# A change to a kernel

A Trainium2 kernel in raw Bass. Each change is traced through the code before it is run; then its result is given, and at the end why.

## The inputs

From the reference program:

~~~python
D_MODEL = 1024
BATCH = 1
SEQ = 256
DEPTH = 2
ATTN_HEAD_DIM = 64
ATTN_HEADS = D_MODEL // (2 * ATTN_HEAD_DIM)
ATTN_WIDTH = ATTN_HEADS * 2 * ATTN_HEAD_DIM
Q_BLOCK = 128
NUM_BUCKETS = 32
MAX_EXACT = NUM_BUCKETS // 2
MAX_DISTANCE = 128
SSD_D_INNER = 2 * D_MODEL
SSD_HEAD_DIM = 64
SSD_HEADS = SSD_D_INNER // SSD_HEAD_DIM
SSD_GROUPS = 4
SSD_D_STATE = 128
SSD_CONV = 4
SSD_CHUNK = 128
SSD_CONV_DIM = SSD_D_INNER + 2 * SSD_GROUPS * SSD_D_STATE
SSD_IN_DIM = 2 * SSD_D_INNER + 2 * SSD_GROUPS * SSD_D_STATE + SSD_HEADS
FFN_DIM = D_MODEL * 7 // 2
N_EXPERTS = 8
TOP_K = 2
NORM_EPS = 1e-6
kernel_name = "hybrid_diffattn_ssd_moe"
_drawn_inputs = setup_inputs
def setup_inputs(seed: int = 0) -> dict:
    key = jax.random.key(seed)
    ks = iter(jax.random.split(key, 40))
    n_even = (DEPTH + 1) // 2
    n_odd = DEPTH // 2
    def nrm(shape, scale):
        return jax.random.normal(next(ks), shape, jnp.float32) * scale
    def gain(shape):
        return 1.0 + nrm(shape, 0.02)
    dt0 = jnp.exp(jax.random.uniform(next(ks), (n_odd, SSD_HEADS), jnp.float32)
                  * (math.log(0.1) - math.log(0.001)) + math.log(0.001))
    dt_bias = dt0 + jnp.log(-jnp.expm1(-dt0))
    a_log = jnp.log(jax.random.uniform(next(ks), (n_odd, SSD_HEADS), jnp.float32, minval=1.0, maxval=16.0))
    return {
        "x": nrm((BATCH, SEQ, D_MODEL), 1.0),
        "rel_bias": nrm((NUM_BUCKETS, ATTN_HEADS), 0.5),
        "norm_mix": gain((DEPTH, D_MODEL)),
        "norm_ffn": gain((DEPTH, D_MODEL)),
        "attn_w_in": nrm((n_even, D_MODEL, 3 * ATTN_WIDTH), D_MODEL ** -0.5),
        "attn_q_gain": gain((n_even, ATTN_HEAD_DIM)),
        "attn_k_gain": gain((n_even, ATTN_HEAD_DIM)),
        "attn_lambda": nrm((n_even, 4, ATTN_HEAD_DIM), 0.1),
        "attn_subln": gain((n_even, 2 * ATTN_HEAD_DIM)),
        "attn_w_out": nrm((n_even, ATTN_WIDTH, D_MODEL), ATTN_WIDTH ** -0.5),
        "ffn_w_gate": nrm((n_even, D_MODEL, FFN_DIM), D_MODEL ** -0.5),
        "ffn_w_up": nrm((n_even, D_MODEL, FFN_DIM), D_MODEL ** -0.5),
        "ffn_w_down": nrm((n_even, FFN_DIM, D_MODEL), FFN_DIM ** -0.5),
        "ssd_w_in": nrm((n_odd, D_MODEL, SSD_IN_DIM), D_MODEL ** -0.5),
        "ssd_conv_w": nrm((n_odd, SSD_CONV, SSD_CONV_DIM), SSD_CONV ** -0.5),
        "ssd_conv_b": nrm((n_odd, SSD_CONV_DIM), 0.02),
        "ssd_dt_bias": dt_bias,
        "ssd_a_log": a_log,
        "ssd_d": gain((n_odd, SSD_HEADS)),
        "ssd_norm": gain((n_odd, SSD_D_INNER)),
        "ssd_w_out": nrm((n_odd, SSD_D_INNER, D_MODEL), SSD_D_INNER ** -0.5),
        "moe_router": nrm((n_odd, D_MODEL, N_EXPERTS), D_MODEL ** -0.5),
        "moe_w_gate": nrm((n_odd, N_EXPERTS, D_MODEL, FFN_DIM), D_MODEL ** -0.5),
        "moe_w_up": nrm((n_odd, N_EXPERTS, D_MODEL, FFN_DIM), D_MODEL ** -0.5),
        "moe_w_down": nrm((n_odd, N_EXPERTS, FFN_DIM, D_MODEL), FFN_DIM ** -0.5),
    }
def setup_inputs(seed=0):
    import zlib
    import numpy as np
    out = dict(_drawn_inputs(seed))
    spreads = {}
    factors = {}
    for name, (base, spread) in spreads.items():
        noise = np.random.default_rng([zlib.crc32(name.encode()), seed]).standard_normal(out[name].shape)
        drawn = base * np.exp(spread * noise) if base else spread * noise
        out[name] = __import__('jax').numpy.asarray(drawn.astype(out[name].dtype))
    for name, factor in factors.items():
        out[name] = (out[name] * factor).astype(out[name].dtype)
    return out
~~~

## The kernel

This version passes the check below. Parts that the changes do not touch are left out, as marked.

~~~python
import math
from contextlib import ExitStack
import numpy as np
import concourse.bass as bass
from concourse import mybir
F32 = mybir.dt.float32
F32R = mybir.dt.float32r
I32 = mybir.dt.int32
ALU = mybir.AluOpType
ACT = mybir.ActivationFunctionType
AX_X = mybir.AxisListType.X
P = 128
D = 1024
KD = D // P
T = 256
TT = T // P
HEADS = 8
HD = 64
# ... lines 19 to 21 left out
GROUPS = 4
# ... lines 23 to 46 left out
NORM_MIX, NORM_FFN, CONV_B, SSD_NORM, SUBLN, Q_GAIN, K_GAIN = 0, 16, 32, 56, 72, 73, 74
# ... lines 48 to 91 left out
class Banks:
# ... lines 93 to 95 left out
        self.at = {}
    def plan(self, name, bank, tile=None):
        self.at[name] = (bank, self.count[bank], self.fulls[bank], tile)
        self.count[bank] += 1
        self.fulls[bank] += tile is None
    def claim(self, pe, name):
        b, k = self.at[name][:2]
        if k:
            pe.wait_ge(self.free[b], k)
    def finish(self, ins, name):
        assert self.at[name][3] is None
        ins.then_inc(self.full[self.at[name][0]], 1)
# ... lines 108 to 113 left out
    def release(self, ins, name):
        ins.then_inc(self.free[self.at[name][0]], 1)
    def released(self, eng, name):
        b, k = self.at[name][:2]
        eng.wait_ge(self.free[b], k + 1)
# ... lines 119 to 144 left out
    tiles += [("ssd_b", 0), ("ssd_c", 0)] + [("ssd_x", t) for t in range(4)] + [("ssd_z", t) for t in range(4)]
    tiles += [("ssd_out", t) for t in range(4)]
# ... lines 147 to 150 left out
        tiles += [("gate", c), ("up", c)]
        if c:
            tiles.append(("down", c - 1))
    tiles.append(("down", NC_F - 1))
    return tiles
def hybrid_trunk(nc, x, rel_bias, norm_mix, norm_ffn, attn_w_in, attn_q_gain, attn_k_gain, attn_lambda,
# ... lines 157 to 166 left out
    with ExitStack() as ctx:
# ... lines 168 to 173 left out
        colB = sb("colB", [P, 80])
# ... lines 175 to 194 left out
        mem = sb("mem", [P, SLOT_AT + RING * SLOT])
        xT = mem[:, 0:HEAD].rearrange("p (k t) -> p k t", k=KD)
        sqT = mem[:, 4 * HEAD:5 * HEAD].rearrange("p (k t) -> p k t", k=KD)
        def slot_mem(s):
            return mem[:, SLOT_AT + s * SLOT:SLOT_AT + (s + 1) * SLOT]
        DENSE_SLOT = [4, 5, 6]
        EXPERT_SLOT = [3, 0, 1, 2, 4, 5, 6]
        def carve(spec, region, at, end):
            got = []
            for shape in spec:
                n = int(np.prod(shape))
                v = region[:, at:at + n]
                if len(shape) > 1:
                    names = " ".join("abc"[:len(shape)])
                    v = v.rearrange(f"p ({names}) -> p {names}", **{"abc"[i]: s for i, s in enumerate(shape)})
# ... lines 210 to 214 left out
        qT, kT, V, oT, bias, A, L, lam_in, st, sqb, rq = carve(
            [(HEADS, T), (HEADS, T), (TT, D), (HEADS, T), (HEADS, T), (2, 384), (2, 2 * 384), (4 * HD,), (2, 16),
             (2, 512), (2, 512)], *LAYER)
        hid, sg = carve([(2, 4 * T), (4, 512)], *LAYER)
        hid = hid.rearrange("p b (f t) -> p b f t", f=4)
        (xsT, BT, CT, xd, xw, Bn, cbm, stS, dec, eC, cvb, wdt, dtv, dta, da, acs, w0, alog, rg) = carve(
# ... lines 221 to 227 stand in the diff
        onehot, ubias = tables[0:BUCKETS + 1, 0:NDIST], tables[0:HEADS, 384:384 + NDIST]
        scratch = nc.dram_tensor("bias_by_distance", (HEADS, 512), F32).ap()
# ... lines 230 to 254 left out
        def C(name, n=P):
            a, b = CONSTS[name]
            return cst[0:n, a:b]
        bank = [ctx.enter_context(nc.psum_tensor(f"bank{b}", [P, 512], F32)) for b in range(8)]
# ... lines 259 to 262 left out
        def dense_tile_end(eng, tile):
            eng.wait_ge(w_used, 4 * DENSE[tile] + 4)
# ... lines 265 to 270 stand in the diff
        B.plan("rowsB", 4), B.plan("rowsA", 5), B.plan("dcol", 6), B.plan("ubias", 7)
        B.plan(("ms", 0), 6)
        for at in range(28):
            if at == BIAS_AT:
                for i in range(4):
                    B.plan(("bias", i), 4 + i % 2)
            if at in QK_MEAN_AT:
                for hf in range(2):
                    B.plan(("qk_ms", 2 * QK_MEAN_AT[at] + hf), QK_MEAN_BANK[QK_MEAN_AT[at]] + hf)
            if at in SCORES_AT:
                for m in range(2):
                    B.plan(("s", SCORES_AT[at], m), 4 + m)
# ... lines 283 to 288 left out
            if at % 4 == 0 and at < 24:
                t = at // 4
                for hf in range(2):
                    if t < 4:
                        B.plan(("qk", 2 * t + hf), 2 * (t % 2) + hf, ("attn_k" if t % 2 else "attn_q", t // 2))
                    else:
                        B.plan(("v", 2 * t - 8 + hf), 2 * (t % 2) + hf, ("attn_v", t - 4))
        for b in range(4):
            B.plan(("attn_acc", b), b, ("attn_out", 1) if b == 3 else None)
        B.plan(("ms", 1), 0)
        for c in range(NC_F):
            for hf in range(2):
                B.plan(("g", c, hf), 4 + hf, ("ffn_gate", c)), B.plan(("u", c, hf), 6 + hf, ("ffn_up", c))
# ... lines 302 to 318 stand in the diff
            B.plan(("ssd_acc", b), b, ("ssd_out", 3) if b == 3 else None)
        XNAT_BANK = {0: 5, 2: 6, 1: 7, 3: 0}
        B.plan("logits", 4)
        for i, b in XNAT_BANK.items():
            B.plan(("xnat", i), b)
        B.plan("rank", 2), B.plan("list0", 7)
        dense_uses = list(B.count)
        J = Banks(full, free, None)
        for c in range(NC_F):
            J.plan(("g", c), c % 2), J.plan(("hidT", c), 6)
        J.plan(("gather", 0), 1), J.plan(("gather", 1), 3)
        J.plan("list", 7)
# ... lines 331 to 368 left out
        taps_done = sem("taps_done")
# ... lines 370 to 381 left out
        xw_ready, arg1_ready, dec_ready, m_ready, ce_ready = (sem(n) for n in (
            "xw_ready", "arg1_ready", "dec_ready", "m_ready", "ce_ready"))
        cbm_ready = sem("cbm_ready")
        z_silu, gated, y_sq, y_rstd, y_ready = (sem(n) for n in ("z_silu", "gated", "y_sq", "y_rstd", "y_ready"))
# ... lines 386 to 425 left out
        def _(sp):
# ... lines 427 to 443 left out
            sp.dma_start(lam_in, attn_lambda.rearrange("o a d -> o (a d)").broadcast_to([P, 4 * HD])).then_inc(in_lam, 16)
# ... lines 445 to 451 left out
            def job_tiles(e, job, first):
                for m, (kind, c) in enumerate(ET):
# ... lines 454 to 458 left out
                    elif slot < 3:
                        sp.wait_ge(y_ready, GROUPS)
# ... lines 461 to 473 left out
        def _(pool):
# ... lines 475 to 490 left out
            nc.gpsimd.tensor_tensor(router[:, :, :], router[:, :, :],
                                    colB[:, NORM_FFN + KD:NORM_FFN + 2 * KD].unsqueeze(2).broadcast_to([P, KD, E]),
# ... lines 493 to 499 left out
            def scale_z(g):
                for hf in range(2):
                    B.released(pool, ("z", g, hf))
                    z_ = zr[:, 4 * g + 2 * hf:4 * g + 2 * hf + 2, :]
                    nc.gpsimd.tensor_tensor(z_, z_, rstd[:, 0:T].unsqueeze(1).broadcast_to([P, 2, T]),
# ... lines 505 to 510 stand in the diff
                nc.gpsimd.tensor_tensor(xw[:, g % 2, :].rearrange("p (h d) -> p h d", d=HD),
# ... lines 512 to 525 stand in the diff
            pool.dma_start(out[0].rearrange("(a p) n -> p a n", p=P), xnat[:, :, :]).then_inc(summed, 16)
            pool.wait_ge(token_rate, 1)
# ... lines 528 to 530 left out
            pool.wait_ge(w_used, WQ + 4 * EXPERT["gate", 2])
# ... lines 532 to 569 left out
        def _(pe):
            def mm(o, lhsT, rhs, start, stop, shared=False):
                return nc.tensor.matmul(o, lhsT, rhs, start=start, stop=stop, skip_group_check=shared)
# ... lines 573 to 603 left out
            def keep_busy(b, products, width=512, moving=cst):
                for _ in range(products):
                    mm(bank[b][:, 0:width], C("ident"), moving[:, 0:width], True, True)
            def project(tile, banks, q, fresh=None):
                if fresh and q == 0:
                    keep_busy(banks[0], 2)
                if fresh == 0 and q == 0:
                    keep_busy(banks[0], 3, 512, xin[:, 0, :])
                if fresh is not None:
                    pe.wait_ge(h_lo, 4 * fresh + q + 1)
                for j in range(2):
                    w = parts(tile, q, j)
                    k = 2 * q + j
                    for m in range(4):
                        last = three(bank[banks[m // 2]][:, (m % 2) * T:(m % 2 + 1) * T],
# ... lines 619 to 625 stand in the diff
                    act, n = row_input(tile)
                    if tile == ("ffn_down", NC_F - 1):
                        B.claim(pe, ("conv", 0))
# ... lines 629 to 634 stand in the diff
                            pe.wait_ge(o_lo, 2 * tile[1] + q // 2 + 1)
                    w = parts(tile, q, 0)
                    for m in range(KD):
                        b = m // 2
                        if first and q == 0 and m % 2 == 0:
                            B.claim(pe, (acc, b))
                        last = three(bank[b][:, (m % 2) * T:(m % 2 + 1) * T], [p[:, m * P:(m + 1) * P] for p in w],
                                     [act[:, part, q, :] for part in range(2)],
                                     first and q == 0 and m % 2 == 0, last_tile and q == 3 and m % 2 == 1)
                        if last_tile and q == 3 and m in (1, 3, 5):
                            B.finish(last, (acc, b))
                    last.then_inc(w_used, 1)
# ... lines 647 to 739 left out
            def step_products():
# ... lines 741 to 744 left out
                for tt in range(TT):
                    for k in range(KD):
                        last = mm(bank[1][:, tt * P:(tt + 1) * P], xT[:, k, tt * P:(tt + 1) * P],
                                  wdt[:, k, :].unsqueeze(1).broadcast_to([P, P // SH, SH]), k == 0, k == KD - 1)
                B.finish(last, "dt")
            def decay_products():
                B.claim(pe, "acs")
                pe.wait_ge(da_ready, 1)
                for c in range(TT):
                    mm(bank[2][:, c * SH:(c + 1) * SH], C("upto"), da[:, c, :], True, True)
                B.finish(mm(bank[2][:, 64:64 + SH], C("ones"), da[:, 0, :], True, True), "acs")
            def group_inputs(g):
                pe.wait_ge(conv_out, 4 + 2 * g + 2)
# ... lines 758 to 775 stand in the diff
                for q in range(4):
                    if t == 1 and q == 1:
                        mean_of_sum(2)
                    if t == 1 and q == 2:
                        step_products()
# ... lines 781 to 793 stand in the diff
                for half in range(2):
                    for c in range(TT):
                        B.claim(pe, ("ab", g, half, c))
                        for q in range(4):
                            h = g * HPG + 4 * half + q
                            last = mm(bank[4 + 2 * half + c][:, q * P:(q + 1) * P],
# ... lines 800 to 812 stand in the diff
                        o = bank[1 + half][HD * (q % 2):HD * (q % 2 + 1), (q // 2) * T:(q // 2 + 1) * T]
                        ch = (4 * half + q) * HD
                        mm(o[:, 0:P], xd[:, g % 2, ch:ch + HD], dec[:, 2 * half, q * P:(q + 1) * P], True, True)
                        mm(o[:, P:T], xd[:, g % 2, 512 + ch:512 + ch + HD], dec[:, 2 * half + 1, q * P:(q + 1) * P],
# ... lines 817 to 832 stand in the diff
                B.released(pe, ("ssd_acc", b))
                for k in (2 * b, 2 * b + 1):
                    for tt in range(TT):
                        last = mm(bank[4][:, tt * P:(tt + 1) * P], xT[:, k, tt * P:(tt + 1) * P],
                                  router[:, k, :].unsqueeze(1).broadcast_to([P, P // E, E]),
                                  k == 0 and tt == 0, k == KD - 1 and tt == TT - 1, True)
            B.finish(last, "logits")
            for i in XNAT_BANK:
                B.claim(pe, ("xnat", i))
                for k in range(4):
                    last = nc.tensor.transpose(bank[XNAT_BANK[i]][:, k * P:(k + 1) * P],
                                               xT[:, 4 * (i % 2) + k, (i // 2) * P:(i // 2 + 1) * P], C("ident"))
                B.finish(last, ("xnat", i))
# ... lines 846 to 955 left out
        def _(act):
# ... lines 957 to 961 left out
            def logs_and_exps():
                nc.scalar.preload_act_table_set("natural_log_exp_and_others")
# ... lines 964 to 1055 left out
            def silu_gate(c):
                for hf in range(2):
                    B.released(act, ("g", c, hf))
                    fn(sg[:, 2 * (c % 2) + hf, :], sg[:, 2 * (c % 2) + hf, :], ACT.Silu).then_inc(gate_silu_done, 1)
# ... lines 1060 to 1065 left out
            def conv_first_tap(t, halves):
                for i in halves:
# ... lines 1068 to 1070 left out
                    for j in range(2):
                        blk = conv_block(i) + j
# ... lines 1073 to 1075 left out
            def conv_silu(k):
                act.wait_ge(taps_done, k + 1)
                dest = BT if k < 2 else CT if k < 4 else xsT
                at = 2 * k - (0 if k < 2 else 4 if k < 4 else 8)
                fn(dest[:, at:at + 2, :], cvb[:, k % 2, :], ACT.Silu).then_inc(conv_out, 1)
            def ssd_decays():
# ... lines 1082 to 1085 left out
                fn(dta[:, :, :], dta[:, :, :], ACT.Ln, bias=C("one")).then_inc(sp_ln, 1)
            def core(g):
                B.ready(act, ("state", g))
                if g >= 2:
                    B.ready(act, ("y", g - 2, 1))
                B.release(nc.scalar.copy(stS[:, g % 2, :], bank[1][:, :]), ("state", g))
                for half in range(2):
                    for c in range(TT):
                        if c == 0:
                            B.released(act, ("ab", g, half, 0))
                        else:
                            act.wait_ge(arg1_ready, 2 * g + half + 1)
                        fn(dec[:, 2 * half + c, :], dec[:, 2 * half + c, :], ACT.Exp).then_inc(dec_ready, 1)
                    B.ready(act, ("ab", g, half, 1))
                    if g:
                        B.ready(act, ("y", g - 1, half))
                    B.release(fn(eC[:, half, :], bank[4 + 2 * half + 1][:, :], ACT.Exp), ("ab", g, half, 1))
# ... lines 1103 to 1107 left out
            def gate_silu(groups):
                for g in groups:
                    act.wait_ge(z_scaled, 2 * g + 2)
                    fn(zr[:, 4 * g:4 * g + 4, :], zr[:, 4 * g:4 * g + 4, :], ACT.Silu).then_inc(z_silu, 1)
            def gated_squares(groups):
                for g in groups:
                    act.wait_ge(gated, g + 1)
                    fn(zr[:, 4 * g:4 * g + 4, :], xsT[:, 4 * g:4 * g + 4, :], ACT.Square).then_inc(y_sq, 1)
            def y_rms(g):
                B.ready(act, ("y_ms", g))
                if g >= 2:
                    act.wait_ge(y_ready, g - 1)
                B.release(fn(rg[:, g % 2, :], bank[4 + g][:, 0:T], ACT.Ln, bias=C("eps")), ("y_ms", g))
                B.released(act, ("y_ms", g))
# ... lines 1122 to 1127 stand in the diff
            def constant_columns():
                for name, dest, src in (("rowsB", colB[:, 16:ROWS_B], bank[4][:, 16:ROWS_B]),
# ... lines 1130 to 1133 left out
                    B.release(nc.scalar.copy(dest, src), name)
            B.ready(act, "mix")
            B.release(nc.scalar.copy(colB[:, 0:16], bank[2][:, 0:16]), "mix")
            B.released(act, "mix")
# ... lines 1138 to 1141 left out
            for n, (kind, t) in enumerate(DT):
# ... lines 1143 to 1159 left out
                if before == ("ssd_c", 0):
                    act.wait_ge(w0_arg, 1)
                    fn(w0, w0, ACT.Exp).then_inc(w0_ready, 1)
                    conv_silu(0)
# ... lines 1164 to 1183 stand in the diff
                    squares(0)
                if before == ("attn_out", 1):
                    raw_hi(1, 2)
                    raw_hi(1, 3)
                    squares(1)
                if before == ("ffn_down", NC_F - 1):
# ... lines 1190 to 1197 stand in the diff
                if (kind, t) == ("ffn_up", 0):
                    logs_and_exps()
                    token_rms(1, T + TT)
                    silu_gate(0)
                if (kind, t) == ("ssd_c", 0):
                    logs_and_exps()
# ... lines 1204 to 1210 left out
                    fn(small[:, 22:24], small[:, 20:22], ACT.Exp).then_inc(lam_exp, 1)
                if (kind, t) == ("ffn_down", NC_F - 2):
# ... lines 1213 to 1227 stand in the diff
                    B.release(nc.scalar.copy(xnat[:, i // 2, (i % 2) * 512:(i % 2 + 1) * 512], bank[b][:, :]), ("xnat", i))
                for tt in range(TT):
                    B.released(act, ("xnat", 2 * tt))
                    B.released(act, ("xnat", 2 * tt + 1))
# ... lines 1232 to 1234 left out
                chain.link(fn(squared, squared, ACT.Ln, bias=C("eps"), scale=1.0 / D))
# ... lines 1236 to 1281 left out
                        tile_finished(act, ("gate", c), job)
# ... lines 1283 to 1286 left out
                    if tile == ("gate", 0):
# ... lines 1288 to 1304 left out
        def _(dve):
            chain = Chain(dve, dve_step)
            link = chain.link
            V_ = nc.vector
            tt_, ts_, stt = V_.tensor_tensor, V_.tensor_scalar, V_.scalar_tensor_tensor
# ... lines 1310 to 1312 left out
            def bias_and_skip_tables():
                dve.wait_ge(in_const, 16)
                dve.wait_ge(in_misc, 16 * N_MISC)
                V_.memset(relb[BUCKETS:BUCKETS + 1, :], MASKED).then_inc(relb_set, 1)
                ts_(small[0:SH, 0:16], C("pair_of", SH), small[0:SH, 16:17], None, ALU.mult).then_inc(relb_set, 1)
# ... lines 1318 to 1326 left out
            def per_token(out, src):
                return tt_(out, src, rstd[:, 0:T].unsqueeze(1).broadcast_to([P, 2, T]), ALU.mult)
            def two(v):
                return v.rearrange("p (a t) -> p a t", a=2)
# ... lines 1331 to 1392 left out
            def attention(at):
# ... lines 1394 to 1427 left out
                if at in O_SCALE_AT:
# ... lines 1429 to 1436 left out
                    V_.tensor_copy(small[:, 31:32], small[:, 24:25]).then_inc(o_ready, 1)
# ... lines 1438 to 1467 left out
            def decays():
# ... lines 1469 to 1471 left out
                stt(out=da[:, :, :], in0=dtv[:, :, :], scalar=-1.0,
                    in1=alog[:, 0, :].unsqueeze(1).broadcast_to([P, TT, SH]), op0=ALU.mult,
                    op1=ALU.mult).then_inc(da_ready, 1)
            def decay_sums():
                B.ready(dve, "acs")
                link(V_.tensor_copy(acs[:, :, :], bank[2][:, 0:TT * SH].rearrange("p (c h) -> p c h", c=TT)))
                link(tt_(w0, bank[2][:, 64:64 + SH], acs[:, 0, :], ALU.subtract))
                B.release(V_.tensor_copy(small[:, 30:31], small[:, 24:25]), "acs")
                V_.tensor_copy(small[:, 31:32], small[:, 24:25]).then_inc(w0_arg, 1)
            def conv_scale(i):
                dve.wait_ge(rstd_ready, 3)
# ... lines 1483 to 1489 stand in the diff
                    sh = 3 - tap
                    for j in range(2):
                        blk = conv_block(i) + j
                        o = cvb[:, i % 2, j * T + sh:(j + 1) * T]
                        last = stt(out=o, in0=xr[:, i % 2, j * T:(j + 1) * T - sh],
                                   scalar=colA[:, 24 * tap + blk:24 * tap + blk + 1], in1=o, op0=ALU.mult, op1=ALU.add)
                    if tap < 2:
                        link(last)
                last.then_inc(taps_done, 1)
            def core_inputs(g):
                for c in range(TT):
                    B.ready(dve, ("xn", g, c))
# ... lines 1502 to 1508 stand in the diff
                        B.ready(dve, ("cb", g))
# ... lines 1510 to 1521 stand in the diff
                        if g and c == 0:
                            B.ready(dve, ("y", g - 1, half))
                        for q in range(4):
                            h = g * HPG + 4 * half + q
                            last = ts_(dec[:, 2 * half + c, q * P:(q + 1) * P],
                                       bank[4 + 2 * half + c][:, q * P:(q + 1) * P], acs[:, c, h:h + 1], 0.0,
                                       ALU.subtract, ALU.min)
                        if c == 0:
                            B.release(last, ("ab", g, half, 0))
                        else:
                            last.then_inc(arg1_ready, 1)
                dve.wait_ge(cbm_ready, g + 1)
                for half in range(2):
                    for c in range(TT):
                        dve.wait_ge(dec_ready, 4 * g + 2 * half + c + 1)
                        o = dec[:, 2 * half + c, :].rearrange("p (h l) -> p h l", l=P)
                        tt_(o, o, cbm[:, g % 2, c * P:(c + 1) * P].unsqueeze(1).broadcast_to([P, 4, P]),
                            ALU.mult).then_inc(m_ready, 1)
            def skip(g):
                for half in range(2):
                    B.ready(dve, ("y", g, half))
                    for j in range(2):
                        blk = 4 * g + 2 * half + j
                        last = stt(out=xsT[:, blk, :], in0=xsT[:, blk, :], scalar=dcol[:, blk:blk + 1],
                                   in1=bank[1 + half][:, j * T:(j + 1) * T], op0=ALU.mult, op1=ALU.add)
                    B.release(last, ("y", g, half))
            def gate(groups):
                for g in groups:
                    dve.wait_ge(z_silu, g + 1)
                    for half in range(2):
# ... lines 1552 to 1568 stand in the diff
            split(0, 0)
            raw_lo(0, 1)
            split(0, 1)
            for n, (kind, t) in enumerate(DT):
# ... lines 1573 to 1581 left out
                if before in (("attn_out", 1), ("ffn_down", NC_F - 1)):
                    acc = "attn_acc" if before[0] == "attn_out" else "ffn_acc"
                    for b in range(3):
                        residual(acc, b)
                    raw_lo(DENSE_NORM[before], 0)
                    residual(acc, 3)
# ... lines 1588 to 1591 left out
                    hidden(before[1])
                if before == ("ffn_gate", 1):
# ... lines 1594 to 1614 stand in the diff
                split(n, 3)
                if n == 0:
                    raw_lo(0, 3)
# ... lines 1618 to 1626 stand in the diff
                    gate_scale(0)
                if before == ("ffn_up", 0):
                    hidden(0)
                if (kind, t) == ("ssd_c", 0):
                    conv_scale(0)
                    conv_scale(1)
                    conv_taps(0)
# ... lines 1634 to 1641 left out
                if (kind, t) == ("ffn_down", NC_F - 2):
                    hidden_lo(NC_F - 1)
# ... lines 1644 to 1657 stand in the diff
                hi, lo = (wsplit[:, EXPERT_BUFFER[q], part, :].rearrange("p (k n) -> p k n", n=w.shape[2])
                          for part in range(2))
                tt_(lo, quarter(w, q), hi.bitcast(F32), ALU.subtract).then_inc(w_lo, 1)
            first_lo(0)
            for b in range(4):
                residual("ssd_acc", b)
# ... lines 1664 to 1667 left out
            B.release(V_.tensor_copy(lg_, bank[4][:, 0:TT * P].rearrange("p (t e) -> p t e", e=P)[:, :, 0:E]), "logits")
            B.released(dve, "logits")
# ... lines 1670 to 1700 left out
            def pass_places():
# ... lines 1702 to 1704 left out
                V_.tensor_copy(flag[:, 1:2], flag[:, 0:1]).then_inc(flag_ready, 1)
# ... lines 1706 to 1723 left out
            def combined_weights():
# ... lines 1725 to 1731 left out
                V_.memset(this_weight, 0.0).then_inc(this_ready, 1)
                V_.tensor_copy(cj[:, :, 0:1], C("token").unsqueeze(2)).then_inc(table_ready, 1)
# ... lines 1734 to 1744 left out
            def first_list():
                B.ready(dve, "list0")
                V_.tensor_copy(this_rate, bank[7][0:SLOTS, JOBS + 1:JOBS + 2]).then_inc(rate_ready, 1)
# ... lines 1748 to 1750 left out
                V_.tensor_copy(small[:, 31:32], small[:, 24:25]).then_inc(list_ready, 1)
            def take_rate(job):
                dve.wait_ge(list_ready, job + 1)
                V_.tensor_copy(this_rate, next_rate).then_inc(rate_ready, 1)
# ... lines 1755 to 1762 left out
            def take_list(job):
# ... lines 1764 to 1766 left out
                V_.tensor_copy(this_weight, next_weight).then_inc(this_ready, 1)
            def next_list(job):
# ... lines 1769 to 1773 left out
                V_.tensor_copy(next_weight, bank[7][0:SLOTS, bass.ds(job + 2, 1)]).then_inc(free[7], 1)
                job_released(dve, "list", job)
                V_.tensor_copy(small[:, 31:32], small[:, 24:25]).then_inc(list_ready, 1)
# ... lines 1777 to 1820 left out
                    if tile == ("gate", 1):
# ... lines 1822 to 1856 left out
~~~

## The check

Each version is built for the chip and then run in the instruction-level simulator with its race detector on. The run must end, and the outputs must be finite and agree with the reference within bounds. A version can fail by a data race, a semaphore race, a deadlock, NaN or inf, wrong values, a read of memory that it has not written, or a refusal by the build. The simulator fills memory that was never written with NaN and refuses most reads of bytes that still belong to an earlier tile.

## Change 1, to the kernel above

~~~diff
--- before.py
+++ after.py
@@ -221,7 +221,7 @@
             [(16, T), (4, T), (4, T), (2, 2 * 512), (2, 512), (2, P), (2, 2 * P), (2, 512), (4, 512), (2, 512),
              (2, 512), (KD, SH), (TT, SH), (TT, SH), (TT, SH), (TT, SH), (SH,), (2, SH), (2, T)], *LAYER)
         zr = slot_mem(3).rearrange("p (b t) -> p b t", b=16)
-        xr = dec[:, 0:2, :]
+        xr = slot_mem(3)[:, 3072:4096].rearrange("p (b n) -> p b n", b=2)
         xin = slot_mem(3)[:, 0:TT * D].rearrange("p (a b) -> p a b", a=TT)
         hankel = slot_mem(3)[:, TT * D:SLOT].rearrange("p (h t) -> p h t", h=HEADS)
         AT = slot_mem(3)[:, 0:HEADS * 384].rearrange("p (h n) -> p h n", h=HEADS)
@@ -265,6 +265,7 @@
         B = Banks(full, free, dense_tile_end)
         DENSE_NORM = {("attn_out", 1): 1, ("ffn_down", NC_F - 1): 2}
         CONV_TILES = [("ssd_b", 0), ("ssd_c", 0)] + [("ssd_x", t) for t in range(4)]
+        CORE_AT = {("ssd_x", 3): 0, ("ssd_z", 0): 1, ("ssd_z", 1): 2, ("ssd_z", 2): 3}
         B.plan("mix", 2)
         for i in range(4):
             B.plan(("x", i), 4 + i)
@@ -302,17 +303,21 @@
         for b in range(4):
             B.plan(("ffn_acc", b), b, ("ffn_down", NC_F - 1) if b == 3 else None)
         B.plan(("ms", 2), 0), B.plan("dt", 1), B.plan("acs", 2)
-        for i in range(12):
+        for i in range(10):
             B.plan(("conv", i), 4 + i % 4, CONV_TILES[i // 2])
         for g in range(GROUPS):
-            B.plan(("xn", g, 0), 1), B.plan(("cb", g), 0), B.plan(("xn", g, 1), 2)
-            B.plan(("z", g, 0), 0, ("ssd_z", g)), B.plan(("z", g, 1), 3, ("ssd_z", g))
+            B.plan(("xn", g, 0), 7), B.plan(("cb", g), 6), B.plan(("xn", g, 1), 4 if g else 1)
+            if g:
+                B.plan(("z", g - 1, 0), 0, ("ssd_z", g - 1)), B.plan(("z", g - 1, 1), 3, ("ssd_z", g - 1))
+            else:
+                B.plan(("conv", 10), 0, CONV_TILES[5]), B.plan(("conv", 11), 3, CONV_TILES[5])
             B.plan(("state", g), 1)
             for half in range(2):
                 for c in range(TT):
                     B.plan(("ab", g, half, c), 4 + 2 * half + c)
             for half in range(2):
                 B.plan(("y", g, half), 1 + half)
+        B.plan(("z", 3, 0), 0, ("ssd_z", 3)), B.plan(("z", 3, 1), 3, ("ssd_z", 3))
         for g in range(GROUPS):
             B.plan(("y_ms", g), 4 + g)
         for b in range(4):
@@ -505,6 +510,8 @@
                                             ALU.mult).then_inc(z_scaled, 1)
             pool.wait_ge(w0_ready, 1)
             for g in range(GROUPS):
+                if g >= 2:
+                    scale_z(g - 2)
                 B.released(pool, ("xn", g, 0))
                 if g >= 2:
                     B.ready(pool, ("state", g - 2))
@@ -512,14 +519,13 @@
                                         xd[:, g % 2, 0:512].rearrange("p (h d) -> p h d", d=HD),
                                         w0[:, g * HPG:(g + 1) * HPG].unsqueeze(2).broadcast_to([P, HPG, HD]),
                                         ALU.mult).then_inc(xw_ready, 1)
-                if g:
-                    scale_z(g - 1)
                 for half in range(2):
                     B.released(pool, ("ab", g, half, 1))
                     nc.gpsimd.tensor_tensor(eC[:, half, :].rearrange("p (h l) -> p h l", l=P),
                                             eC[:, half, :].rearrange("p (h l) -> p h l", l=P),
                                             CT[:, g, P:T].unsqueeze(1).broadcast_to([P, 4, P]),
                                             ALU.mult).then_inc(ce_ready, 1)
+            scale_z(GROUPS - 2)
             scale_z(GROUPS - 1)
             for i in XNAT_BANK:
                 B.released(pool, ("xnat", i))
@@ -619,7 +625,7 @@
                                      [p[:, m * P:(m + 1) * P] for p in w], [h2[:, part, k, :] for part in range(2)],
                                      k == 0 and m % 2 == 0, k == KD - 1 and m % 2 == 1)
                 last.then_inc(w_used, 1)
-            def down(acc, tile, first, last_tile):
+            def down(acc, tile, first, last_tile, between=None):
                 if acc == "attn_acc":
                     act = in2[2 * tile[1]]
                 else:
@@ -629,6 +635,8 @@
                         keep_busy(4, 2)
                     pe.wait_ge(in_lo, n + 1)
                 for q in range(4):
+                    if between:
+                        between(q)
                     if acc == "attn_acc":
                         attention(24 + 4 * tile[1] + q)
                         if q % 2 == 0:
@@ -758,18 +766,16 @@
                 for c in range(TT):
                     B.claim(pe, ("xn", g, c))
                     for b in range(4):
-                        last = nc.tensor.transpose(bank[1 + c][:, b * P:(b + 1) * P],
+                        last = nc.tensor.transpose(bank[B.at["xn", g, c][0]][:, b * P:(b + 1) * P],
                                                    xsT[:, 4 * g + b, c * P:(c + 1) * P], C("ident"))
                     B.finish(last, ("xn", g, c))
                     if c == 0:
                         B.claim(pe, ("cb", g))
                         for cc in range(TT):
-                            mm(bank[0][:, cc * P:(cc + 1) * P], BT[:, g, cc * P:(cc + 1) * P],
+                            mm(bank[6][:, cc * P:(cc + 1) * P], BT[:, g, cc * P:(cc + 1) * P],
                                CT[:, g, cc * P:(cc + 1) * P], True, True)
-                        B.finish(nc.tensor.transpose(bank[0][:, T:T + P], BT[:, g, 0:P], C("ident")), ("cb", g))
-            for t, tile in enumerate(CONV_TILES):
-                if tile == CONV_TILES[-1]:
-                    group_inputs(0)
+                        B.finish(nc.tensor.transpose(bank[6][:, T:T + P], BT[:, g, 0:P], C("ident")), ("cb", g))
+            for t, tile in enumerate(CONV_TILES[:-1]):
                 banks = (4 + (2 * t) % 4, 5 + (2 * t) % 4)
                 for hf in range(2):
                     B.claim(pe, ("conv", 2 * t + hf))
@@ -781,13 +787,12 @@
                     if t == 2 and q == 0:
                         decay_products()
                     project(tile, banks, q, 2 if t == 0 else None)
-            for g in range(GROUPS):
-                if g:
-                    group_inputs(g)
+            for tile, g in CORE_AT.items():
+                group_inputs(g)
                 for hf in range(2):
-                    B.claim(pe, ("z", g, hf))
+                    B.claim(pe, ("z", g - 1, hf) if g else ("conv", 10 + hf))
                 for q in range(2):
-                    project(("ssd_z", g), (0, 3), q)
+                    project(tile, (0, 3), q)
                 B.claim(pe, ("state", g))
                 pe.wait_ge(xw_ready, g + 1)
                 B.finish(mm(bank[1][:, :], Bn[:, g % 2, :], xw[:, g % 2, :], True, True), ("state", g))
@@ -800,13 +805,11 @@
                                       da[:, c, h:h + 1].broadcast_to([P, P]), C("upto"), True, True)
                         B.finish(last, ("ab", g, half, c))
                 for q in range(2, 4):
-                    project(("ssd_z", g), (0, 3), q)
+                    project(tile, (0, 3), q)
                 B.released(pe, ("xn", g, 1))
                 B.released(pe, ("state", g))
                 for half in range(2):
                     B.claim(pe, ("y", g, half))
-                    if g == 0 and half == 0:
-                        keep_busy(1, 3)
                     pe.wait_ge(m_ready, 4 * g + 2 * half + 2)
                     pe.wait_ge(ce_ready, 2 * g + half + 1)
                     for q in range(4):
@@ -817,16 +820,27 @@
                            True, False)
                         last = mm(o[:, P:T], stS[:, g % 2, ch:ch + HD], eC[:, half, q * P:(q + 1) * P], False, True)
                     B.finish(last, ("y", g, half))
-            for g in range(GROUPS):
+            def mean_of_group(g):
                 B.claim(pe, ("y_ms", g))
-                if g == 3:
-                    keep_busy(7, 5)
                 pe.wait_ge(y_sq, g + 1)
                 for b in range(4):
                     last = mm(bank[4 + g][:, 0:T], C("mean_g"), zr[:, 4 * g + b, :], b == 0, b == 3)
                 B.finish(last, ("y_ms", g))
+            for hf in range(2):
+                B.claim(pe, ("z", 3, hf))
+            for q in range(4):
+                if q == 0:
+                    mean_of_group(0)
+                if q == 3:
+                    mean_of_group(1)
+                project(("ssd_z", 3), (0, 3), q)
+            def later_means(q):
+                if q == 1:
+                    mean_of_group(2)
+                if q == 2:
+                    mean_of_group(3)
             for g in range(GROUPS):
-                down("ssd_acc", ("ssd_out", g), g == 0, g == 3)
+                down("ssd_acc", ("ssd_out", g), g == 0, g == 3, later_means if g == 1 else None)
             pe.wait_ge(router_ready, 1)
             B.claim(pe, "logits")
             for b in range(4):
@@ -1122,6 +1136,8 @@
                 fn(rg[:, g % 2, :], rg[:, g % 2, :], ACT.Exp, scale=-0.5).then_inc(y_rstd, 1)
             def y_hi(g):
                 act.wait_ge(y_ready, g + 1)
+                if g in (1, 2):
+                    dense_tile_end(act, ("ssd_z", 3))
                 if g == 3:
                     dense_tile_end(act, ("ssd_out", 0))
                 input_hi(("ssd_out", g), xsT[:, 4 * g:4 * g + 4, :])
@@ -1164,20 +1180,21 @@
                 if before in CONV_TILES:
                     i = CONV_TILES.index(before)
                     if i:
+                        if i == 5:
+                            nc.scalar.preload_act_table(ACT.Silu)
                         conv_silu(2 * i - 1)
                         conv_first_tap(i, (2 * i, 2 * i + 1))
+                        if i == 5:
+                            logs_and_exps()
                 if before[0] == "ssd_z":
                     copy_z(before[1])
-                if before == ("ssd_z", GROUPS - 1):
-                    gate_silu([GROUPS - 1])
-                    logs_and_exps()
+                if before == ("ssd_z", 0):
+                    nc.scalar.preload_act_table(ACT.Silu)
+                    conv_silu(10)
+                if before == ("ssd_z", 2):
                     y_rms(0)
-                    gated_squares([GROUPS - 1])
-                    for g in range(1, GROUPS):
-                        y_rms(g)
-                        y_hi(g - 1)
-                if before == ("ssd_out", 0):
-                    y_hi(GROUPS - 1)
+                if before == ("ssd_z", 3):
+                    y_hi(1)
                 split(n, 3)
                 if n == 0:
                     raw_hi(0, 3)
@@ -1190,8 +1207,27 @@
                     raw_hi(2, 2)
                     raw_hi(2, 3)
                     squares(2)
+                if before == ("ssd_z", 2):
+                    gated_squares([1])
+                if before == ("ssd_z", 3):
+                    nc.scalar.preload_act_table(ACT.Silu)
+                    gate_silu([2, 3])
+                if before == ("ssd_out", 0):
+                    y_rms(2)
                 attention(4 * n + 1)
                 split(n + 1, 0)
+                if before == ("ssd_z", 0):
+                    conv_silu(11)
+                    logs_and_exps()
+                if before == ("ssd_z", 1):
+                    nc.scalar.preload_act_table(ACT.Silu)
+                    gate_silu([0, 1])
+                    logs_and_exps()
+                if before == ("ssd_z", 2):
+                    y_hi(0)
+                if before == ("ssd_out", 0):
+                    y_hi(2)
+                    y_rms(3)
                 if n == 0:
                     constant_columns()
                     token_rms(0, T + TT)
@@ -1213,15 +1249,21 @@
                     hidden_hi(NC_F - 1)
                 if (kind, t) == ("ssd_c", 0):
                     ssd_decays()
-                if before in CONV_TILES and before != ("ssd_b", 0):
+                if before in CONV_TILES[1:-1]:
                     conv_silu(2 * CONV_TILES.index(before))
-                if (kind, t) == ("ssd_z", 0):
-                    conv_silu(11)
-                if kind == "ssd_z":
-                    core(t)
-                    if t == GROUPS - 1:
-                        gate_silu(range(t))
-                        gated_squares(range(t))
+                if (kind, t) == ("ssd_x", 3):
+                    logs_and_exps()
+                if (kind, t) in CORE_AT:
+                    core(CORE_AT[kind, t])
+                if before == ("ssd_z", 1):
+                    gated_squares([0])
+                if before == ("ssd_z", 2):
+                    y_rms(1)
+                if before == ("ssd_z", 3):
+                    gated_squares([2, 3])
+                    logs_and_exps()
+                if before == ("ssd_out", 0):
+                    y_hi(3)
             def router_turns():
                 for i, b in XNAT_BANK.items():
                     B.ready(act, ("xnat", i))
@@ -1483,7 +1525,7 @@
                 B.ready(dve, ("conv", i))
                 if i >= 2:
                     dve.wait_ge(taps_done, i - 1)
-                B.release(per_token(two(xr[:, i % 2, :]), two(bank[4 + i % 4][:, :])), ("conv", i))
+                B.release(per_token(two(xr[:, i % 2, :]), two(bank[B.at["conv", i][0]][:, :])), ("conv", i))
             def conv_taps(i):
                 dve.wait_ge(conv_first, i + 1)
                 for tap in range(3):
@@ -1502,7 +1544,7 @@
                     if g >= 2 and c == 0:
                         B.ready(dve, ("y", g - 2, 1))
                     B.release(tt_(xd[:, g % 2, c * 512:(c + 1) * 512].rearrange("p (h d) -> p h d", d=HD),
-                                  bank[1 + c][:, :].rearrange("p (h d) -> p h d", d=HD),
+                                  bank[B.at["xn", g, c][0]][:, :].rearrange("p (h d) -> p h d", d=HD),
                                   dtv[:, c, g * HPG:(g + 1) * HPG].unsqueeze(2).broadcast_to([P, HPG, HD]), ALU.mult),
                               ("xn", g, c))
                     if c == 0:
@@ -1510,12 +1552,10 @@
                         if g >= 2:
                             B.ready(dve, ("state", g - 2))
                         tt_(cbm[:, g % 2, :].rearrange("p (c l) -> p c l", l=P),
-                            bank[0][:, 0:T].rearrange("p (c l) -> p c l", l=P),
+                            bank[6][:, 0:T].rearrange("p (c l) -> p c l", l=P),
                             C("upto").unsqueeze(1).broadcast_to([P, TT, P]), ALU.mult).then_inc(cbm_ready, 1)
-                        B.release(V_.tensor_copy(Bn[:, g % 2, :], bank[0][:, T:T + P]), ("cb", g))
+                        B.release(V_.tensor_copy(Bn[:, g % 2, :], bank[6][:, T:T + P]), ("cb", g))
             def core(g):
-                if g == 0:
-                    dve.wait_ge(taps_done, 12)
                 for half in range(2):
                     for c in range(TT):
                         B.ready(dve, ("ab", g, half, c))
@@ -1552,17 +1592,14 @@
                         B.released(dve, ("y", g, half))
                     tt_(xsT[:, 4 * g:4 * g + 4, :], xsT[:, 4 * g:4 * g + 4, :], zr[:, 4 * g:4 * g + 4, :],
                         ALU.mult).then_inc(gated, 1)
-            def ssd_norm_groups():
-                for g in range(GROUPS):
-                    dve.wait_ge(y_rstd, g + 1)
-                    for b in range(4):
-                        blk = 4 * g + b
-                        last = stt(out=xsT[:, blk, :], in0=xsT[:, blk, :],
-                                   scalar=colB[:, SSD_NORM + blk:SSD_NORM + blk + 1], in1=rg[:, g % 2, :],
-                                   op0=ALU.mult, op1=ALU.mult)
-                    last.then_inc(y_ready, 1)
-                    if g:
-                        y_lo(g - 1)
+            def ssd_norm(g):
+                dve.wait_ge(y_rstd, g + 1)
+                for b in range(4):
+                    blk = 4 * g + b
+                    last = stt(out=xsT[:, blk, :], in0=xsT[:, blk, :],
+                               scalar=colB[:, SSD_NORM + blk:SSD_NORM + blk + 1], in1=rg[:, g % 2, :],
+                               op0=ALU.mult, op1=ALU.mult)
+                last.then_inc(y_ready, 1)
             def y_lo(g):
                 input_lo(("ssd_out", g), xsT[:, 4 * g:4 * g + 4, :])
             raw_lo(0, 0)
@@ -1594,21 +1631,18 @@
                     hidden_lo(0)
                 if before[0] == "ffn_down" and before[1] < NC_F - 2:
                     hidden_lo(before[1] + 1)
-                if before in CONV_TILES:
+                if before in CORE_AT:
+                    skip(CORE_AT[before])
+                if before in CONV_TILES[1:-1]:
                     i = CONV_TILES.index(before)
-                    if i:
-                        conv_scale(2 * i)
-                        conv_scale(2 * i + 1)
-                        conv_taps(2 * i)
-                if before[0] == "ssd_z":
-                    skip(before[1])
-                if kind == "ssd_z" and t:
-                    core_inputs(t)
-                if before == ("ssd_z", GROUPS - 1):
-                    gate([GROUPS - 1])
-                    ssd_norm_groups()
-                if before == ("ssd_out", 0):
-                    y_lo(GROUPS - 1)
+                    conv_scale(2 * i)
+                    conv_scale(2 * i + 1)
+                if (kind, t) in CORE_AT:
+                    core_inputs(CORE_AT[kind, t])
+                if before in CONV_TILES[1:-1]:
+                    conv_taps(2 * i)
+                if before == ("ssd_z", 3):
+                    ssd_norm(1)
                 if before in (("attn_out", 1), ("ffn_down", NC_F - 1)):
                     raw_lo(DENSE_NORM[before], 2)
                 scores(4 * n + 1)
@@ -1618,9 +1652,24 @@
                     sum_squares(0)
                 if before in (("attn_out", 1), ("ffn_down", NC_F - 1)):
                     raw_lo(DENSE_NORM[before], 3)
+                if before == ("ssd_z", 0):
+                    conv_taps(11)
+                if before == ("ssd_z", 1):
+                    gate([0])
+                if before == ("ssd_z", 2):
+                    ssd_norm(0)
+                if before == ("ssd_z", 3):
+                    y_lo(1)
+                if before == ("ssd_out", 0):
+                    ssd_norm(2)
                 attention(4 * n + 1)
                 scores(4 * n + 2)
                 split(n + 1, 0)
+                if before == ("ssd_z", 2):
+                    y_lo(0)
+                if before == ("ssd_out", 0):
+                    y_lo(2)
+                    ssd_norm(3)
                 if before in (("attn_out", 1), ("ffn_down", NC_F - 1)):
                     sum_squares(DENSE_NORM[before])
                 if (kind, t) == ("ffn_up", 0):
@@ -1644,14 +1693,22 @@
                 if (kind, t) == ("ssd_c", 0):
                     decays()
                     conv_taps(1)
-                if before in CONV_TILES and before != ("ssd_b", 0):
+                if before in CONV_TILES[1:-2]:
                     conv_taps(2 * CONV_TILES.index(before) + 1)
-                if (kind, t) == CONV_TILES[-1]:
-                    core_inputs(0)
-                if kind == "ssd_z":
-                    core(t)
-                    if t == GROUPS - 1:
-                        gate(range(t))
+                if (kind, t) in CORE_AT:
+                    core(CORE_AT[kind, t])
+                if (kind, t) == ("ssd_x", 3):
+                    conv_scale(10)
+                    conv_taps(9)
+                    conv_scale(11)
+                if before == ("ssd_x", 3):
+                    conv_taps(10)
+                if before == ("ssd_z", 1):
+                    gate([1])
+                if before == ("ssd_z", 3):
+                    gate([2, 3])
+                if before == ("ssd_out", 0):
+                    y_lo(3)
             def first_lo(q):
                 w = expert_landed(dve, ET[0], 0)
                 dve.wait_ge(w_hi, WQ + q + 1)
~~~

### Trace

1. Hunks in order.
- `xr` moves from `dec[:, 0:2, :]` to slot 3 columns 3072:4096, and `CORE_AT` is new.
- Plan: conv 10/11 move to banks 0/3, xn(g,0) to 7, cb to 6, xn(g,1) to 1 or 4. z(g-1) follows the inputs of group g, with z(3) last.
- Pool: `scale_z(g - 2)` now opens trip g.
- PE: `down` gains `between`. Group inputs use the new banks. Core g runs inside tile X3, Z0, Z1 or Z2 (ssd_x 3, ssd_z 0..2). The four means spread over Z3 and O1 (ssd_out 1).
- ACT: Z3-end waits in `y_hi(1)` and `y_hi(2)`, with silu, squares and rms calls moved.
- DVE: bank lookups, the `taps_done` 12 wait removed, `ssd_norm_groups` split, calls moved.

2. `xr` shape: 4096-3072 = 1024 columns as (2, 512), matching `xr[:, i % 2, :]` and the taps' `j * T` slices. In `zr` (16 blocks of 256) the same bytes are blocks 12..15, group 3. Can `copy_z(3)` overwrite `xr` early? ACT runs it when `before` is Z3. ACT has earlier run `conv_silu(11)`, whose `act.wait_ge(taps_done, k + 1)` is 12, so every DVE tap has read `xr`. The first taps that read it precede on ACT, and each DVE tap waits for its first tap (`dve.wait_ge(conv_first, i + 1)`), so the same wait covers them. `scale_z(3)` waits for z(3,·) released. Closed.

3. Older tenants of those columns are `hankel` (2048:4096) and `xin`, both from the attention layer; AT ends at 3072. The first new write, `conv_scale(0)`, waits on `rstd_ready` 3 and on conv 0 ready, after the whole FFN. Dense weights use slots 4..6. The expert load of slot 3 is governed by left-out lines.

4. Removed wait `dve.wait_ge(taps_done, 12)`: it kept `core(0)` from writing `dec` while `xr` lay there. With `xr` elsewhere, nothing of the convolution is in `dec`. Its removal is necessary too, because `conv_taps(11)` now comes two tiles later on DVE.

5. Bank orders against PE.
- Bank 0: ms 2, conv 10, z0, z1, z2, z3, ssd_acc 0. PE: conv 10 in X3, then z(g-1) for g=1..3, then z(3), then `down`. Same.
- Bank 3: ffn_acc 3, conv 11, z halves, ssd_acc 3. Same.
- Bank 1: dt, xn(0,1), state 0, y(0,0), state 1, y(1,0). Same, as xn(g,1) for g>0 is in 4.
- Bank 2: acs, y(0,1), y(1,1), and so on.
- Bank 4: conv 0, 4, 8, ab(0,0,0), xn(1,1), ab(1,0,0), ..., y_ms 0.
- Bank 6: conv 2, 6, cb 0, ab(0,1,0), cb 1, ..., y_ms 2.
- Bank 7: conv 3, 7, xn(0,0), ab(0,1,1), xn(1,0), ..., y_ms 3.
- Bank 5: conv 1, 5, 9, the ab series, y_ms 1.

Each claim needs `free[b]` at its index, so one tenant lives at a time and the totals follow `B.count`.

6. Bank 7 is read by DVE and then ACT in ab(g,1,1). Could xn(g+1,0) overwrite DVE's read? The release is ACT's `eC` Exp, after `act.wait_ge(arg1_ready, 2 * g + half + 1)`, so DVE has finished. This orders the bank between the engines, which the Trainium skill's PSUM page requires per bank and quadrant.

7. Convolution indices. DVE scales 0,1 at ssd_c; 2..9 under `CONV_TILES[1:-1]`; 10 and 11 at the end of X3. Taps: 0,1; then 2..7 in pairs; 8 in X3; 9 after `conv_scale(10)`; 10 at the end of Z0; 11 in Z1. `conv_scale(10)` waits `taps_done` 9 (taps 0..8), so `xr[:, 0]` is free. `conv_scale(11)` waits 10 and taps(9) precede it. No self-wait.

ACT silus run 0..8 through X3, 9 in Z0, and 10 and 11 in Z1. First taps (10,11) follow `conv_silu(9)`, and `cvb[:, 0]` was read by silu 8 before them.

8. PE's `conv_out` waits: group 0 needs 6, having silu 5 in X2's iteration. Group 1 needs 8: silu 7 at the start of X3. Group 2 needs 10: silu 9 in Z0. That needs tap 9, hence the end of X3 on PE, which comes before group 2 and before y0. Group 3 needs 12: silu 11 in Z1 before ACT's `core(2)`. Tap 11 follows DVE's `skip(1)` and `core_inputs(2)`, whose PE producers precede group 3. No cycle.

9. Does pool `scale_z(0)` before `xw(2)` block? It needs z0 released by `copy_z(0)`, early in ACT's Z1 iteration. That needs Z0's four quarters, which PE issues before group 2. In trip 3, `scale_z(1)` needs `copy_z(1)`, at the start of ACT's Z2. ACT then waits in `gate_silu([0, 1])` for `z_scaled` 4, which pool reaches before `xw(3)`; pool's trip 2 needs ACT's `core(2)`, already past. No cycle.

10. DVE in Z2: `gate([0])` waits `z_silu` 1, which ACT gives after `split(n + 1, 0)`. PE can use Z2's early quarters, since `core_inputs(3)` and `split(n, 3)` precede the gate on DVE. ACT then does `core(3)` and squares 0 after `gated` 1; DVE does `core(3)` and `gate([1])`. Every trip has its partner.

11. Z3: PE claims z(3,·), freed by `copy_z(2)`, which ACT runs before `y_rms(0)`. Mean 0 needs `y_sq` 1, from the end of Z2. `y_rms(0)` then needs no Z3 quarter. Mean 1, before q=3, needs `y_sq` 2: squares 1 need `gated` 2 from Z2. `ssd_norm(0)` gives `y_ready` 1, `y_hi(0)` follows, and O0 gets its input.

In O0, `gate_silu([2, 3])` needs `z_scaled` 8 after `copy_z(3)`; DVE gates 2 and 3, ACT squares them, so `y_sq` reaches 4. O1's means at q=1 and q=2 can go. `y_rms(2)` waits `y_ready` 1 and `y_rms(3)` waits 2, protecting `rg[:, g % 2]`.

12. Accumulation: Z3's project writes banks 0/3 while means use 4/5; O1 adds to 0..3 while means use 6/7. The Trainium skill's rule that a start clears bits over its whole bank therefore touches no open group.

13. `y_hi(0)` now runs before Z3 has finished reading `h2`. Is its destination inside `h2`? `y_hi` adds `dense_tile_end(act, ("ssd_z", 3))` for g in (1, 2) only, and g=3 waits for ssd_out 0. The layouts of `in2`, `h2` and `row_input` are left out. The printed lines show no overlap for group 0, so this stays the open risk.

14. Operands: pool touches only SBUF in its moved calls. DVE's `tensor_tensor` calls have one PSUM input each, with `dtv` and `C("upto")` in SBUF. `ssd_norm(g)` keeps the old body. `y_lo(g)` was called at a lag of one and is now called for 0..3 explicitly. `preload_act_table` is not defined in the printed lines; its operand is an enum already in use.

15. Weighing: no cycle, double tenancy or unordered reuse appears. The riskiest printed access is `xr` over `zr` group 3, closed by `conv_silu(11)` waiting for `taps_done` 12 on ACT before `copy_z(3)`. The unseen destination of `y_hi(0)` remains as possible data race. The forecast is a pass.

Verdict before the run: it passes the check (chance of passing: 79 in 100).

### Result

The version failed with a data race.

~~~text
RaceCondition: Single-core race (core 0)
READ(mem) without proper synchronization with prior op WRITE(mem) which is DVE instruction #493, but this READ is only synchronized with DVE instructions through #491.
Prior Instruction I-11464 : DVE TensorCopy out=[dt.float32@mem_set+11392:[[34816, 128], [1, 128]]] in=[dt.float32@bank6_set+256:[[512, 128], [1, 128]]]  update:S[free6]++1
Current Instruction I-4872 :  PE Matmult wait:S[xw_ready]>=2 out=[dt.float32@bank1_set:[[512, 128], [1, 512]]] in=[dt.float32@mem_set+10752:[[34816, 128], [1, 512]], dt.float32@mem_set+11392:[[34816, 128], [1, 128]]] start_tensor_calc=True stop_tensor_calc=True tile_size=(128, 128) tile_position=(0, 0)  update:S[full1]++1
~~~

## Trying a fix

The reader is PE's `state` product of group 1 (`xw_ready` >= 2). Its prior writer, DVE #493, is the copy of bank 6 columns 256:384 into `Bn`, which releases `("cb", 1)`. `core_inputs` writes `xd`, `cbm`, `Bn` in that order; pool's `xw` waits only for the first, hence synchronization through #491. Formerly `cb` lay in bank 0 and the claim of `("z", g, 0)` waited for its release. Now bank 6 is next claimed by `("ab", g, 1, 0)`, after the state product. Group 0 is covered by `xn(0,1)` in bank 1, whose release follows the copy; later groups put it in bank 4. Moving `cb` in the plan set this off. PE needs `cb`'s release before reading `Bn`; waiting there keeps the new banks and covers every group.

~~~diff
--- before.py
+++ after.py
@@ -796,4 +796,5 @@
                 B.claim(pe, ("state", g))
                 pe.wait_ge(xw_ready, g + 1)
+                B.released(pe, ("cb", g))
                 B.finish(mm(bank[1][:, :], Bn[:, g % 2, :], xw[:, g % 2, :], True, True), ("state", g))
                 for half in range(2):
~~~

The wait on `free[6]` counts the release that rides on the `Bn` copy, for groups 1 to 3 alike. DVE reaches that copy without needing the state product of the same group, so no cycle arises. The next increment of `free[6]` belongs to `ab(g,1,0)`, which PE issues later, and no count changes. `xd` keeps its own wait on `xn(g,1)`. The unprinted destination of `y_hi(0)` could still hide a second race; a pass is likelier. Chance of passing: 82 in 100.

The patched version passed the check.

The run confirms that PE's added wait closes the reported race and that no deadlock or second race shows in the simulator; the patched version was not run on a chip. It cures the fault: the state product now waits on the increment that the `Bn` copy itself makes. At group 0 the wait repeats an order already held. The new banks and tile order all stay. The wait could equally stand before `B.claim(pe, ("state", g))`.

## Why change 1 failed

The rule that decides the case is the message's own: a read must be synchronized with the earlier write. The Trainium skill's architecture overview says engines synchronize only through semaphores, so on a chip PE could read what those bytes held before the copy.

The trace in hindsight. The fault was in a place no step visited: the reader of `Bn`. Step 5 checked the moved banks only as tenancies ("one tenant lives at a time"), and step 1 listed "cb to 6" without asking which waits had depended on bank 0. Correct bank order does not by itself order the reads of SBUF results copied out of a bank. Setting `pe.wait_ge(xw_ready, g + 1)` beside Pool's `B.released(pool, ("xn", g, 0))` and DVE's order in `core_inputs` would have shown it.

Step 15's "no cycle, double tenancy or unordered reuse appears" missed this class, a read too early after a write, so its forecast of a pass was wrong. Recounted, step 7's tap counts and step 5's listed bank orders agree with the printed lines. Step 13's open risk about `y_hi(0)` was not what the failing run reported, and the patched version passes with those lines unchanged. Step 3 wrongly named `xin` as an older tenant of columns 3072:4096: `xin` is `slot_mem(3)[:, 0:TT * D]`, columns 0:2048, so of the two only `hankel` lies there. That slip does not bear on this race.

To carry over. When a PSUM tenant moves to another bank, find what the wait in its old successor's claim also ordered, and check that each SBUF result copied out of that tenant is still ordered before its reader, by that wait or by any other, for every trip.
